# A change to a kernel

A Trainium2 kernel in Tile. Each change is traced through the code before it is run; then its result is given, and at the end why.

## The inputs

From the reference program:

~~~python
D_MODEL = 1024
BATCH = 1
SEQ = 256
DEPTH = 4
CTX_LEN = 256
GRID_W = 64
N_MIXERS = 3
N_SGU_LAYERS = (DEPTH + 2) // 3
N_RWKV_LAYERS = (DEPTH + 1) // 3
N_MLA_LAYERS = DEPTH // 3
RMS_EPS = 1e-6
SGU_WIDTH = 2 * D_MODEL
SGU_CHUNK = 128
SGU_GROUPS = 8
SGU_GROUP_W = SGU_WIDTH // SGU_GROUPS
RWKV_HEAD = 64
RWKV_WIDTH = D_MODEL
RWKV_HEADS = RWKV_WIDTH // RWKV_HEAD
RWKV_DECAY_LORA = 64
RWKV_ICLR_LORA = 64
RWKV_LN_EPS = 64e-5
RWKV_N_LERP = 6
MLA_HEADS = 16
MLA_NOPE = 128
MLA_ROPE = 64
MLA_QK_DIM = MLA_NOPE + MLA_ROPE
MLA_VDIM = 128
MLA_Q_RANK = 768
MLA_KV_RANK = 256
MLA_WIDTH = MLA_HEADS * MLA_VDIM
MLA_QBLOCK = 128
MLA_SCALE = MLA_QK_DIM ** -0.5
ROPE_BASE = 10000.0
ROPE_FREQS_PER_AXIS = MLA_ROPE // 4
kernel_name = 'hybrid_sgu_rwkv7_mla_dit_trunk'
~~~

The reference program's inputs, by name, type and shape:

~~~text
x: float32 [1, 256, 1024]
c: float32 [1, 1024]
ctx: float32 [1, 256, 1024]
c_ctx: float32 [1024]
ada_w: float32 [4, 1024, 3072]
ada_b: float32 [4, 3072]
sgu_w_in: float32 [2, 1024, 6144]
sgu_gain: float32 [2, 2048]
sgu_w_s: float32 [2, 8, 128, 128]
sgu_b_s: float32 [2, 8, 128]
sgu_w_out: float32 [2, 2048, 1024]
rwkv_mu: float32 [1, 6, 1024]
rwkv_w_in: float32 [1, 4, 1024, 1024]
rwkv_w_lora1: float32 [1, 2, 1024, 64]
rwkv_w_lora2: float32 [1, 2, 64, 1024]
rwkv_w0: float32 [1, 2, 1024]
rwkv_a_lora1: float32 [1, 2, 1024, 64]
rwkv_a_lora2: float32 [1, 2, 64, 1024]
rwkv_a0: float32 [1, 2, 1024]
rwkv_k_k: float32 [1, 1024]
rwkv_k_a: float32 [1, 1024]
rwkv_r_k: float32 [1, 16, 64]
rwkv_ln_gain: float32 [1, 1024]
rwkv_ln_bias: float32 [1, 1024]
rwkv_w_out: float32 [1, 1024, 1024]
mla_w_in: float32 [1, 1024, 3136]
mla_q_norm: float32 [1, 768]
mla_kv_norm: float32 [1, 256]
mla_w_uq: float32 [1, 768, 3072]
mla_w_ukv: float32 [1, 256, 4096]
mla_qk_gain_q: float32 [1, 192]
mla_qk_gain_k: float32 [1, 192]
mla_w_out: float32 [1, 2048, 1024]
~~~

## The kernel

This version passes the check below. Parts that the changes do not touch are left out, as marked.

~~~python
from contextlib import ExitStack
import numpy as np
import concourse.bass as bass
import concourse.tile as tile
from concourse import mybir
F32 = mybir.dt.float32
F32R = mybir.dt.float32r
AF = mybir.ActivationFunctionType
ALU = mybir.AluOpType
AX = mybir.AxisListType
PSUM = bass.MemoryType.PSUM
D = 1024
KD = 8
T = 512
# ... lines 15 to 24 left out
def layout(inp):
# ... lines 26 to 43 left out
    for c, nm in enumerate("rkvz"):
        o["rw_" + nm] = fm_tiles(a["rwkv_w_in"][0, c], 8, 2)
    o["rw_o"] = fm_tiles(a["rwkv_w_out"][0], 8, 2)
    for nm in "wa":
# ... lines 48 to 54 left out
    o["masks"] = np.tile(np.concatenate([strict, incl], 1), (2, 1))
# ... lines 56 to 83 left out
def body(tc, I, out, upto=4, dbg=None):
    nc = tc.nc
    ctx = ExitStack()
    const = ctx.enter_context(tc.tile_pool(name="const", bufs=1))
    V, S, PE = nc.vector, nc.scalar, nc.tensor
    def ps(name, tag=None):
        tag = tag or env["ps"][0][0]
        return env["pp"].tile([128, 512], F32, tag=tag, name=name, bufs=dict(env["ps"])[tag])
    def pool(stack, name, **kw):
        return stack.enter_context(tc.tile_pool(name=name, bufs=1, reuse_waits="tile", **kw))
    def act_set(name):
        tc.keep_in_program_order(S.preload_act_table_set(name))
    def interleave(*flows):
        flows = [iter(f) for f in flows]
        while flows:
            for f in list(flows):
                if next(f, flows) is flows:
                    flows.remove(f)
    env = {}
    def at(name, dtype=F32, shape=(128, 512)):
        if shape[1] <= 256 and env["nb"]:
            return env["a"].tile(list(shape), dtype, tag="b", name=name, bufs=env["nb"])
        return env["a"].tile(list(shape), dtype, tag="a", name=name, bufs=env["na"])
# ... lines 107 to 128 left out
    ident = load("ident", I["ident"], [128, 128])
# ... lines 130 to 135 left out
    def wload(src, n=2048):
# ... lines 137 to 147 left out
    S.activation(th, cond, AF.Tanh, scale=0.5)
    V.scalar_tensor_tensor(out=th, in0=th, scalar=1.0, in1=cond, op0=ALU.add, op1=ALU.mult)
    V.tensor_scalar(scp[:, :, 0:2], th, 0.5, None, ALU.mult)
    mods = [const.tile([128, 24, 2], F32, name=f"mod{i}") for i in range(4)]
    def ada_first(chunks):
        pt = ps("adaT")
        for n in chunks:
# ... lines 155 to 159 left out
            pm = ps("adap")
# ... lines 161 to 203 left out
    def sq_add(k, t0):
# ... lines 205 to 207 left out
        else:
            sq = accp.tile([128, T], F32, tag="sq", name="sq", bufs=2)
# ... lines 210 to 213 left out
    def rsqrt_bc(dst, src, scale, bias):
        S.activation(dst, src, AF.Ln, scale=scale, bias=bias)
        S.activation(dst, dst, AF.Exp, scale=-0.5)
# ... lines 217 to 222 left out
    def norm_mod(m, t0, hs):
        r = norm_rstd(t0)
        for k in range(KD):
# ... lines 226 to 229 left out
            split(h[:, t0:T], hs[k][:, :, t0:T])
    def pair(name, n=T):
        return env["a"].tile([128, 2, n], F32R, tag="p" if n == T else "a", name=name, bufs=env["npair"] if n == T else env["na"])
    def split(src, x):
        S.copy(x[:, 0], src)
        V.tensor_tensor(x[:, 1], src, x[:, 0], ALU.subtract)
# ... lines 236 to 243 left out
    def both(p, n, name="pb"):
        t = at(name, shape=(128, n))
        S.copy(t, p[:, 0:n])
        if n == 256:
            V.tensor_tensor(t, t, p[:, 256:512], ALU.add)
        return t
    def out_proj(src, sT, m, t0, sq=True, done=None):
        for o in range(KD):
            p = ps("op")
            if o % 2 == 0:
                hi, lo = wload(src[o // 2])
            for k in range(8):
                sl = slice((k * 2 + o % 2) * 128, (k * 2 + o % 2 + 1) * 128)
                mm3(p, hi[:, sl], lo[:, sl], sT[k], k == 0, k == 7)
            if t0:
                for c in range(2):
                    V.scalar_tensor_tensor(out=xT[:, o, t0:T], in0=p[:, c * 256:c * 256 + 256], scalar=m[:, 16 + o, 1:2],
                                           in1=xT[:, o, t0:T], op0=ALU.mult, op1=ALU.add)
            else:
                for c, a, b in segs(t0):
                    V.scalar_tensor_tensor(out=xT[:, o, a:b], in0=p[:, a:b], scalar=m[:, 16 + o, c:c + 1],
                                           in1=xT[:, o, a:b], op0=ALU.mult, op1=ALU.add)
            if sq:
# ... lines 267 to 269 left out
    def sgu(j, m, t0, done=None, mid=None):
        n = T - t0
        tbs = list(range(t0 // 128, 4))
        hs = [pair("hp") for _ in range(KD)]
        gain = load(f"sgu_gain{j}", I[f"sgu_gain{j}"], [128, 16])
        ws = env["a"].tile([128, 8, 128], F32, tag="ws", name="ws")
        nc.sync.dma_start(out=ws, in_=I[f"sgu_ws{j}"])
        bs = env["a"].tile([128, 8, 128], F32, tag="bs", name="bs")
        nc.sync.dma_start(out=bs, in_=I[f"sgu_bs{j}"])
# ... lines 279 to 282 left out
        norm_mod(m, t0, hs)
        ss = const.tile([128, 4, 4], F32, tag="ss", name="ss")
        v = {}
        for c in range(4):
            pv = {tb: ps("pv") for tb in tbs}
            for half in range(2):
                whi, wlo = wload(I[f"sgu_v{j}"][c * 2 + half])
                for kk in range(4):
                    k = half * 4 + kk
                    for tb in tbs:
                        sl = slice(tb * 128, tb * 128 + 128)
                        ws_ = slice(kk * 512, kk * 512 + 512)
                        PE.matmul(pv[tb], hs[k][:, 0, sl], whi[:, ws_], start=k == 0, stop=False)
                        PE.matmul(pv[tb], hs[k][:, 0, sl], wlo[:, ws_], start=False, stop=False)
                        PE.matmul(pv[tb], hs[k][:, 1, sl], whi[:, ws_], start=False, stop=k == 7)
            for tb in tbs:
                if tb % 2 == 0:
                    v2 = env["a"].tile([128, 2, T], F32, tag="p", name="v", bufs=env["npair"])
                v[c, tb] = v2[:, tb % 2, :]
                S.activation(v[c, tb], pv[tb], AF.Gelu_apprx_tanh)
                sq = at("vsq")
                S.activation(sq, v[c, tb], AF.Square, accum_out=ss[:, tb, c:c + 1])
# ... lines 305 to 307 left out
        V.tensor_reduce(out=rs[:, t0 // 128:], in_=ss[:, t0 // 128:, :], op=ALU.add, axis=AX.X)
        rsqrt_bc(rs[:, t0 // 128:], rs[:, t0 // 128:], 1.0 / 2048, eps)
# ... lines 310 to 314 left out
        for g in range(8):
            pu, pz = [], []
            for nm, dst in (("u", pu), ("z", pz)):
                whi, wlo = wload(I[f"sgu_{nm}{j}"][g])
                for b in range(2):
                    p = ps("p" + nm)
                    for k in range(KD):
                        sl = slice(k * 256 + b * 128, k * 256 + b * 128 + 128)
                        mm3(p, whi[:, sl], wlo[:, sl], hs[k][:, :, t0:T], k == 0, k == 7)
                    dst.append(both(p, 256, nm) if n == 256 else p)
            for b in range(2):
                pm = ps("pm")
                for i, tb in enumerate(tbs):
                    d0 = g * 256 + b * 128
                    PE.matmul(pm[:, i * 128:(i + 1) * 128], v[d0 // 512, tb][:, d0 % 512:d0 % 512 + 128], ws[:, g, :],
                              start=True, stop=True)
                q = g * 2 + b
                tz, gu, mx = at("tz", shape=(128, n)), at("gu", shape=(128, n)), at("mx", shape=(128, n))
                S.activation(tz, pz[b], AF.Tanh, scale=0.5)
                V.scalar_tensor_tensor(out=tz, in0=tz, scalar=1.0, in1=pz[b], op0=ALU.add, op1=ALU.mult)
                S.activation(gu, pu[b], AF.Gelu_apprx_tanh)
                V.tensor_tensor(gu, gu, tz, ALU.mult)
                V.scalar_tensor_tensor(out=mx.rearrange("p (c q) -> p c q", c=nb),
                                       in0=pm[:, 0:n].rearrange("p (c q) -> p c q", c=nb), scalar=gh[:, q:q + 1],
                                       in1=bh[:, g, None, :].to_broadcast([128, nb, 128]), op0=ALU.mult, op1=ALU.add)
# ... lines 340 to 342 left out
                sT.append(s)
            if g % 4 == 3:
                last = g == 7
                out_proj(I[f"sgu_o{j}"][4 * (g // 4):4 * (g // 4) + 4], sT, m, t0, sq=last and j == 0, done=done if last else None)
                sT = []
    KAPPA2 = 0.5 * float(np.exp(-0.5))
    def rwkv(m):
        vec = load("rw_vec", I["rw_vec"], [128, 15, 8])
        masks = load("masks", I["masks"], [128, 128])
        bd = load("bd", I["bd"], [128, 128])
        bdm = const.tile([128, 128], F32, name="bdm")
        V.tensor_scalar(bdm, bd, 1.0 / 64, None, ALU.mult)
        half = const.tile([128, 5, 8], F32, name="half")
        V.tensor_scalar(half[:, 0:4, :], vec[:, 6:10, :], 0.5, None, ALU.mult)
        V.tensor_scalar(half[:, 4, :], vec[:, 11, :], 0.5, None, ALU.mult)
        kab = const.tile([128, 8], F32, name="kab")
        V.tensor_scalar(kab, half[:, 4, :], -1.0, 1.0, ALU.mult, ALU.add)
        eps12 = const.tile([128, 1], F32, name="eps12")
        nc.gpsimd.memset(eps12, 1e-12)
        epsln = const.tile([128, 1], F32, name="epsln")
        nc.gpsimd.memset(epsln, 64e-5)
        lstack = ExitStack()
        lp = pool(lstack, "rkv", side="right")
        wl = lp.tile([128, T], F32, name="wl")
        al = lp.tile([128, T], F32, name="al")
        dp = lstack.enter_context(tc.tile_pool(name="dram", bufs=1, space=bass.MemoryType.DRAM))
        spill = {}
        hstack = ExitStack()
        with phase("1", 5, 16):
            hx = pool(hstack, "hx", side="right")
            hp, xx = [], []
            rstd = norm_rstd(0)
            for k in range(KD):
                p = hx.tile([128, 2, 258], F32, tag="hp", name="hp", bufs=8)
                nc.gpsimd.memset(p[:, :, 0:258:257], 0.0)
                t = at("t")
                V.tensor_tensor(t, xT[:, k, :], rstd, ALU.mult)
                for c in range(2):
                    S.activation(p[:, c, 1:257], t[:, c * 256:(c + 1) * 256], AF.Identity, scale=m[:, 8 + k, c:c + 1], bias=m[:, k, c:c + 1])
                x = hx.tile([128, 2, 256], F32, tag="xx", name="xx", bufs=8)
                V.tensor_tensor(x, p[:, :, 0:256], p[:, :, 2:258], ALU.add)
                V.scalar_tensor_tensor(out=x, in0=x, scalar=0.5, in1=p[:, :, 1:257], op0=ALU.mult, op1=ALU.subtract)
                hp.append(p)
                xx.append(x)
            def lerp(c):
                res = []
                for k in range(KD):
                    t = at("xs")
                    V.scalar_tensor_tensor(out=t.rearrange("p (c t) -> p c t", c=2), in0=xx[k], scalar=vec[:, c, k:k + 1],
                                           in1=hp[k][:, :, 1:257], op0=ALU.mult, op1=ALU.add)
                    x = pair("xs")
                    split(t, x)
                    res.append(x)
                return res
            def proj(src, ob, n, xs, evac):
                for o in range(n):
                    if o % ob == 0:
                        hi, lo = wload(src[o // ob], 1024 * ob)
                    p = ps("pj")
                    for k in range(KD):
                        sl = slice((k * ob + o % ob) * 128, (k * ob + o % ob + 1) * 128)
                        mm3(p, hi[:, sl], lo[:, sl], xs[k], k == 0, k == KD - 1)
                    evac(o, p)
            proj(I["rw_w1"], 1, 1, lerp(4), lambda o, p: S.activation(wl, p, AF.Tanh))
            proj(I["rw_a1"], 1, 1, lerp(5), lambda o, p: S.copy(al, p))
            def keep(nm):
                def f(o, p):
                    t = hx.tile([128, T], F32, tag="ev", name="ev", bufs=4)
                    if nm == "z":
                        S.activation(t, p, AF.Tanh, scale=0.5)
# ... lines 413 to 428 stand in the diff
        cmask = st("cmask", [128, 8, 64], 1)
        nc.gpsimd.memset(cmask, 1.0)
        nc.gpsimd.memset(cmask[:, :, 0:1], 0.0)
# ... lines 432 to 607 stand in the diff
                        q = 64 * h
                        PE.matmul(px[q:q + 32, uu * 32:uu * 32 + 32], GT[q + 32:q + 64, u, :], X[q + 32:q + 64, u, 32:64],
                                  start=True, stop=True, tile_position=(q + 32, q))
# ... lines 611 to 678 stand in the diff
                S.activation(y, y, AF.Identity, scale=vec[:, 13, o:o + 1], bias=vec[:, 14, o:o + 1])
                V.tensor_tensor(y, y, f["bonus"][pr], ALU.add)
# ... lines 681 to 695 stand in the diff
                t = at("s")
                nc.sync.dma_start(out=t, in_=spill["s", o])
                sT[o] = pair("s")
                split(t, sT[o])
            out_proj(I["rw_o"], sT, m, 0)
        lstack.close()
    def mla(m):
        with phase("2", 0, 0, 2, psum=(("pA", 4), ("pB", 4))):
            ep = env["a"]
            def tl(tag, shape, bufs, dtype=F32):
                return ep.tile(list(shape), dtype, tag=tag, name=tag, bufs=bufs)
            q256 = [128, 256]
            vec = tl("vec", [128, 12], 1)
            nc.sync.dma_start(out=vec, in_=I["ml_vec"])
            rope = tl("rope", [128, 2, 256], 1)
            nc.sync.dma_start(out=rope, in_=I["rope"])
            swap = tl("swap", [128, 128], 1)
            nc.sync.dma_start(out=swap, in_=I["swap"])
            lsc = tl("lsc", [128, 1], 1)
            nc.gpsimd.memset(lsc, float(-0.5 * np.log(192.0)))
            X = slice(256, 512)
            hs = [[None] * KD for c in range(2)]
            r = norm_rstd(0, tl("lt", [128, T], 3))
            act_set("exp_and_others")
            for k in range(KD):
                h = tl("lt", [128, T], 3)
                V.tensor_tensor(h, xT[:, k, :], r, ALU.mult)
                for c, a, b in segs(0)[::-1]:
                    hs[c][k] = tl("hx" if c else "s", [128, 2, 256], 8 if c else 16, F32R)
                    S.activation(h[:, a:b], h[:, a:b], AF.Identity, scale=m[:, 8 + k, c:c + 1], bias=m[:, k, c:c + 1])
                    split(h[:, a:b], hs[c][k])
            hx = hs[1]
            def mm256(w, ob, o, xs, dst):
                p = ps("fm", "pA")
                for k, x in enumerate(xs):
                    sl = slice((k * ob + o) * 128, (k * ob + o + 1) * 128)
                    mm3(p, w[0][:, sl], w[1][:, sl], x, k == 0, k == len(xs) - 1)
                S.copy(dst, p[:, 0:256])
                V.tensor_tensor(dst, dst, p[:, 256:512], ALU.add)
            def latent(blocks, g0, width, n, tag):
                acc = None
                for b in blocks:
                    sq = tl("lt", [128, T], 3)[:, 0:n]
                    S.activation(sq, b, AF.Square)
                    if acc is None:
                        acc = sq
                    else:
                        V.tensor_tensor(acc, acc, sq, ALU.add)
                p = ps("lss", "pB")
                PE.matmul(p[:, 0:n], ones, acc, start=True, stop=True)
                r = tl("e", [128, T], 2)[:, 0:n]
                rsqrt_bc(r, p[:, 0:n], 1.0 / width, eps)
                res = []
                for i, b in enumerate(blocks):
                    V.scalar_tensor_tensor(out=b, in0=b, scalar=vec[:, g0 + i:g0 + i + 1], in1=r, op0=ALU.mult, op1=ALU.mult)
                    x = tl(tag, [128, 2, n], len(blocks), F32R)
                    split(b, x)
                    res.append(x)
                return res
            zs = []
            for t in range(8):
                w = wload(I["ml_z"][t])
                for o in range(2):
# ... lines 759 to 761 left out
                    S.activation(tz, z, AF.Tanh, scale=0.5)
                    V.scalar_tensor_tensor(out=z, in0=tz, scalar=1.0, in1=z, op0=ALU.add, op1=ALU.mult)
                    zs.append(z)
            act_set("natural_log_exp_and_others")
            cq = []
            for t in range(3):
                w = wload(I["ml_cq"][t])
                for o in range(2):
                    if o == 0:
                        cv = tl("v", [128, 2, 256], 4)
                    cq.append(cv[:, o])
                    mm256(w, 2, o, hx, cq[-1])
            w = wload(I["ml_ckv"][0])
            ckv = []
            for o in range(2):
                ckv.append(tl("s", [128, T], 16))
                for c in range(2):
                    mm256(w, 2, o, hs[c], ckv[-1][:, c * 256:c * 256 + 256])
            w = wload(I["ml_kr"][0], 1024)
            kr = tl("s", [128, T], 16)
            for c in range(2):
                mm256(w, 1, 0, hs[c], kr[:, c * 256:c * 256 + 256])
# ... lines 784 to 786 left out
            S.activation(krs, kr[0:64], AF.Square)
            krg = tl("krg", [128, T], 1)
            S.activation(krg, kr, AF.Identity, scale=vec[:, 11:12])
            def rotate(dst, src):
                p = ps("sw", "pA")
                PE.matmul(p[:, 0:256], swap, src, start=True, stop=True)
                t = tl("t1", q256, 5)
                V.tensor_tensor(t, p[:, 0:256], rope[:, 1], ALU.mult)
                V.tensor_tensor(dst, src, rope[:, 0], ALU.mult)
                V.tensor_tensor(dst, dst, t, ALU.add)
            krr = tl("t1", q256, 5)
            rotate(krr, krg[:, X])
            V.tensor_copy(krg[:, X], krr)
            def project(g, d):
                w = wload(I["ml_kv"][g], 1792)
                kss, d["kn"], kraw = [], [], []
                d["krh"] = tl("hx", [128, T], 8)
                for hh in range(2):
                    p = ps("kn", "pA")
                    for k in range(2):
                        sl = slice(k * 256 + hh * 128, k * 256 + hh * 128 + 128)
                        mm3(p, w[0][:, sl], w[1][:, sl], ckv[k], k == 0, k == 1)
                    t = tl("hx", [128, T], 8)
                    S.copy(t, p)
                    sq = tl("lt", [128, T], 3)
                    S.activation(sq, t, AF.Square)
                    V.tensor_tensor(sq[0:64], sq[0:64], krs, ALU.add)
                    p = ps("kss", "pA")
                    PE.matmul(p, ones, sq, start=True, stop=True)
                    kss.append(p)
                    kraw.append(t)
                    yield
                d["v"] = []
                for tb in range(4):
                    if tb % 2 == 0:
                        p = ps("pv", "pA")
                        t = tl("v", [128, 2, 256], 4)
                    for k in range(2):
                        sl, ws = slice(tb * 128, tb * 128 + 128), slice(512 + k * 256, 768 + k * 256)
# ... lines 826 to 829 left out
                    if tb % 2:
                        S.copy(t.rearrange("p a b -> p (a b)"), p)
                        yield
                    d["v"].append(t[:, tb % 2])
                for hh in range(2):
                    hf = slice(64 * hh, 64 * hh + 64)
                    r = tl("lt", [128, T], 3)
                    rsqrt_bc(r, kss[hh], 1.0 / 192, eps)
                    V.scalar_tensor_tensor(out=kraw[hh], in0=kraw[hh], scalar=vec[:, 10:11], in1=r, op0=ALU.mult, op1=ALU.mult)
                    d["kn"].append(kraw[hh])
                    V.tensor_tensor(d["krh"][hf], krg[hf], r[hf], ALU.mult)
                    yield
                qo, ro, qrs = tl("qo", q256, 2), tl("qr", q256, 2), tl("t1", q256, 5)
                wq = (w[0][:, 1024:1792], w[1][:, 1024:1792])
                mm256(wq, 1, 0, cq, qo)
                S.activation(qrs, qo, AF.Square)
                S.activation(qo, qo, AF.Identity, scale=vec[:, 9:10])
                yield
                rotate(ro, qo)
                d["qo"], d["qr"], d["qn"] = qo, ro, []
                yield
                w = wload(I["ml_qn"][g], 1536)
                pq = ps("qss", "pA")
                for hh in range(2):
                    hf = slice(64 * hh, 64 * hh + 64)
                    t = tl("qn", q256, 4)
                    mm256(w, 2, hh, cq, t)
                    sq = tl("t1", q256, 5)
                    S.activation(sq, t, AF.Square)
                    V.tensor_tensor(sq[hf], sq[hf], qrs[hf], ALU.add)
                    for qb in range(2):
                        PE.matmul(pq[:, hh * 2 + qb:hh * 2 + qb + 1], sq[:, qb * 128:qb * 128 + 128], ones[:, 0:1], start=True, stop=True)
                    S.activation(t, t, AF.Identity, scale=vec[:, 8:9])
                    d["qn"].append(t)
                    yield
                rq = tl("rq", [128, 4], 2)
                S.activation(rq, pq[:, 0:4], AF.Ln, scale=1.0 / 192, bias=eps)
                S.activation(rq, rq, AF.Exp, scale=-0.5, bias=lsc)
                d["rq"] = rq
                yield
            sT = []
            def attend(g, d):
                rq = d["rq"]
                for hh in range(2):
                    hf = slice(64 * hh, 64 * hh + 64)
                    pT = tl("pT", [128, 4, 256], 2)
                    pt = []
                    for qb in range(2):
                        qs = slice(qb * 128, qb * 128 + 128)
                        j = hh * 2 + qb
                        p = ps("sc", "pB")
# ... lines 881 to 889 left out
                        dg = tl("dg", [128, 128], 3)
# ... lines 891 to 908 left out
            nxt = {}
            interleave(project(0, nxt))
            for g in range(8):
                cur, nxt = nxt, {}
# ... lines 913 to 950 left out
~~~

## The check

Each version is built for the chip and then run in the instruction-level simulator with its race detector on. The run must end, and the outputs must be finite and agree with the reference within bounds. A version can fail by a data race, a semaphore race, a deadlock, NaN or inf, wrong values, a read of memory that it has not written, or a refusal by the build. The simulator fills memory that was never written with NaN and refuses most reads of bytes that still belong to an earlier tile. Tile gives a tile its slot at its first write; tiles of one tag take their slots in the order in which the code first writes them, while other ready work may be reordered; a deadlock over slots is found when the kernel is built.

## Change 1, to the kernel above

~~~diff
--- before.py
+++ after.py
@@ -413,16 +413,27 @@
                         V.scalar_tensor_tensor(out=t, in0=t, scalar=1.0, in1=p, op0=ALU.add, op1=ALU.mult)
                     else:
                         S.copy(t, p)
+                    if nm == "k":
+                        kk, sq = at("kk"), at("kksq")
+                        S.activation(kk, p, AF.Identity, scale=vec[:, 10, o:o + 1])
+                        S.activation(sq, kk, AF.Square)
+                        q = ps("kks")
+                        PE.matmul(q, bd, sq, start=True, stop=True)
+                        rsqrt_bc(sq, q, 1.0, eps12)
+                        V.tensor_tensor(kk, kk, sq, ALU.mult)
+                        spill["kk", o] = dp.tile([128, T], F32, name=f"kk{o}")
+                        nc.sync.dma_start(out=spill["kk", o], in_=kk)
                     spill[nm, o] = dp.tile([128, T], F32, name=f"{nm}{o}")
                     nc.sync.dma_start(out=spill[nm, o], in_=t)
                 return f
+            act_set("natural_log_exp_and_others")
             for c, nm in ((1, "k"), (0, "r"), (2, "v"), (3, "z")):
                 proj(I["rw_" + nm], 2, 8, lerp(c), keep(nm))
             hstack.close()
         sT = [None] * KD
         sstack = ExitStack()
         sp = pool(sstack, "scan")
-        env["ps"] = (("ps", 8),)
+        env["ps"] = (("f", 2), ("s", 2), ("t", 1), ("c", 3))
         env["pp"] = pool(sstack, "pscan", space=PSUM)
         def st(tag, shape, bufs, dtype=F32):
             return sp.tile(list(shape), dtype, tag=tag, name=tag, bufs=bufs)
@@ -432,176 +443,134 @@
         Pt = [st(f"P{i}", [128, 8, 65], 1) for i in range(2)]
         for p in Pt:
             nc.gpsimd.memset(p[:, :, 0:1], 1.0)
-        Xb = [st(f"X{i}", [128, 32, 64], 1) for i in range(1)]
-        for x in Xb:
-            for h in range(2):
-                nc.gpsimd.memset(x[64 * h + 32:64 * h + 64, :, 0:32], 0.0)
         def rev(t, n):
             v = t.rearrange("p (s t) -> p s t", s=2)
             return v[:, :, ::-1] if n else v
         def seg(t):
             return t.rearrange("p (s t) -> p s t", s=2)
-        NF, NU = 15, 28
-        def features(g, f, pr):
-            w2 = {}
-            for nm in "wa":
-                w2[nm] = st("w2" + nm, [128, 128], 2)
-                nc.sync.dma_start(out=w2[nm], in_=I[f"rw_{nm}2"][:, (g * 2 + pr) * 128:(g * 2 + pr + 1) * 128])
-            def fetch(nm, o):
-                t = st("f", [128, T], NF)
-                nc.sync.dma_start(out=t, in_=spill[nm, o])
-                return t
-            o = g * 2 + pr
-            fs = slice(0, 128)
-            ko, ro, vo = fetch("k", o), fetch("r", o), fetch("v", o)
-            kk = st("f", [128, T], NF)
-            S.activation(kk, ko, AF.Identity, scale=vec[:, 10, o:o + 1])
-            sq = st("f", [128, T], NF)
-            S.activation(sq, kk, AF.Square)
-            p = ps("kks")
-            PE.matmul(p, bd, sq, start=True, stop=True)
-            rsqrt_bc(sq, p, 1.0, eps12)
-            V.tensor_tensor(kk, kk, sq, ALU.mult)
-            kd = []
-            for n in range(2):
-                lane = n * 2 + pr
-                pw, pa = ps("pw"), ps("pa")
-                PE.matmul(pw, w2["w"][64 * n:64 * n + 64, fs], wl[64 * n:64 * n + 64, :], start=True, stop=True)
-                PE.matmul(pa, w2["a"][64 * n:64 * n + 64, fs], al[64 * n:64 * n + 64, :], start=True, stop=True)
-                tw, ta = st("f", [128, T], NF), st("f", [128, T], NF)
-                S.activation(rev(tw, n), seg(pw), AF.Tanh, scale=0.5, bias=half[:, n, o:o + 1])
-                S.activation(rev(ta, n), seg(pa), AF.Tanh, scale=0.5, bias=half[:, 2 + n, o:o + 1])
-                V.tensor_scalar(tw, tw, 1.0, None, ALU.add)
-                c = st("f", [128, T], NF)
-                V.tensor_tensor_scan(c, cmask.rearrange("p c t -> p (c t)"), tw, 0.0, ALU.mult, ALU.add)
-                P = Pt[n]
-                S.activation(P[:, :, 1:65], c.rearrange("p (c t) -> p c t", c=8), AF.Exp, scale=-KAPPA2)
-                S.activation(c, c, AF.Exp, scale=KAPPA2)
-                nc.gpsimd.tensor_copy(f["PC"][:, lane, :], P[:, :, 64])
-                ar = st("AR", [128, 8, 2, 64], 5)
-                c8 = lambda x: x.rearrange("p (c t) -> p c t", c=8)
-                ar4 = ar.rearrange("p (s c) a t -> p s c a t", s=2)
-                P4 = P.rearrange("p (s c) t -> p s c t", s=2)
-                def r4(x):
-                    return rev(x, n).rearrange("p s (c t) -> p s c t", c=4)
-                for sgm in range(2):
-                    V.tensor_tensor(ar4[:, sgm, :, 0, :], r4(kk)[:, sgm], P4[:, sgm, :, 0:64], ALU.mult)
-                    V.tensor_tensor(ar4[:, sgm, :, 1, :], r4(ro)[:, sgm], P4[:, sgm, :, 1:65], ALU.mult)
-                f["AR"][lane] = ar
-                B, K = st("f", [128, T], NF), st("f", [128, T], NF)
-                V.scalar_tensor_tensor(out=seg(B), in0=seg(ta), scalar=1.0, in1=rev(kk, n), op0=ALU.add, op1=ALU.mult)
-                V.scalar_tensor_tensor(out=B, in0=B, scalar=-0.5, in1=c, op0=ALU.mult, op1=ALU.mult)
-                S.activation(ta, ta, AF.Identity, scale=half[:, 4, o:o + 1], bias=kab[:, o:o + 1])
-                V.tensor_tensor(seg(ta), seg(ta), rev(ko, n), ALU.mult)
-                V.tensor_tensor(K, ta, c, ALU.mult)
-                kd.append(ta)
-                f["B"][lane], f["K"][lane] = B, K
-                if n == 0:
-                    f["v"][lane] = vo
-                else:
-                    vr = st("f", [128, T], NF)
-                    S.copy(seg(vr), rev(vo, 1))
-                    f["v"][lane] = vr
-            V.tensor_tensor(seg(kd[0]), seg(kd[0]), rev(kd[1], 1), ALU.add)
-            V.scalar_tensor_tensor(out=kd[0], in0=kd[0], scalar=vec[:, 12, o:o + 1], in1=ro, op0=ALU.mult, op1=ALU.mult)
-            p = ps("bon")
-            PE.matmul(p, bd, kd[0], start=True, stop=True)
-            b = st("bonus", [128, T], 2)
-            V.tensor_tensor(b, p, vo, ALU.mult)
-            f["bonus"][pr] = b
-        def scores(f, sc, pr):
-            EA, ER, BK, UV, H0 = sc
-            lanes = [pr, 2 + pr]
-            for i2 in range(4):
-                ER[pr, i2] = st("u", [128, 2, 2, 2, 64], NU)
-                UV[pr, i2] = st("u", [128, 2, 2, 2, 64], NU)
-                pv = ps("pv")
-                pv4 = pv[:, 0:256].rearrange("p (i n k) -> p i n k", i=2, n=2)
-                pe = [ps("pe") for h in range(2)]
-                pe5 = [p.rearrange("p (i n a t) -> p i n a t", i=2, n=2, a=2) for p in pe]
-                for ii in range(2):
-                    i = i2 * 2 + ii
-                    ts = slice(i * 64, i * 64 + 64)
-                    for n, l in enumerate(lanes):
-                        for kind in range(2):
-                            for h in range(2):
-                                hs, os_ = slice(64 * h, 64 * h + 64), slice(64 - 64 * h, 128 - 64 * h)
-                                src = f["BK"[kind]][l]
-                                PE.matmul(pe5[h][(hs, os_)[kind], ii, n], src[hs, ts], f["AR"][l][hs, i, :, :], start=True, stop=True)
+        NF = 9
+        H = [slice(0, 64), slice(64, 128)]
+        def features(g, f):
+            for pr in range(2):
+                o = g * 2 + pr
+                w2 = {}
+                for nm in "wa":
+                    w2[nm] = st("w2" + nm, [128, 128], 2)
+                    nc.sync.dma_start(out=w2[nm], in_=I[f"rw_{nm}2"][:, o * 128:(o + 1) * 128])
+                def fetch(nm, tag="f", n=NF):
+                    t = st(tag, [128, T], n)
+                    nc.sync.dma_start(out=t, in_=spill[nm, o])
+                    return t
+                ko, ro, kk, vo = fetch("k"), fetch("r"), fetch("kk"), fetch("v", "v", 6)
+                kd = []
+                for n in range(2):
+                    lane = n * 2 + pr
+                    pw = ps("pw", "f")
+                    PE.matmul(pw, w2["w"][H[n], :], wl[H[n], :], start=True, stop=True)
+                    tw = st("f", [128, T], NF)
+                    S.activation(rev(tw, n), seg(pw), AF.Tanh, scale=0.5, bias=half[:, n, o:o + 1])
+                    nc.gpsimd.tensor_scalar(tw, tw, 1.0, None, ALU.add)
+                    pa = ps("pa", "f")
+                    PE.matmul(pa, w2["a"][H[n], :], al[H[n], :], start=True, stop=True)
+                    ta = st("f", [128, T], NF)
+                    S.activation(rev(ta, n), seg(pa), AF.Tanh, scale=0.5, bias=half[:, 2 + n, o:o + 1])
+                    yield
+                    c = st("f", [128, T], NF)
+                    c8 = c.rearrange("p (c t) -> p c t", c=8)
+                    V.tensor_tensor_scan(c, cmask.rearrange("p c t -> p (c t)"), tw, 0.0, ALU.mult, ALU.add)
+                    P = Pt[n]
+                    S.activation(P[:, :, 1:65], c8, AF.Exp, scale=-KAPPA2)
+                    S.activation(c, c, AF.Exp, scale=KAPPA2)
+                    nc.gpsimd.tensor_copy(f["PC"][:, lane, :], P[:, :, 64])
+                    yield
+                    def r4(x):
+                        return rev(x, n).rearrange("p s (c t) -> p s c t", c=4)
+                    for sg in range(2):
+                        ar = st("AR", [128, 4, 2, 64], 12)
+                        V.tensor_tensor(ar[:, :, 0, :], r4(kk)[:, sg], P[:, sg * 4:sg * 4 + 4, 0:64], ALU.mult)
+                        V.tensor_tensor(ar[:, :, 1, :], r4(ro)[:, sg], P[:, sg * 4:sg * 4 + 4, 1:65], ALU.mult)
+                        f["AR"][lane, sg] = ar
+                    yield
+                    b = tw
+                    V.scalar_tensor_tensor(out=seg(b), in0=seg(ta), scalar=1.0, in1=rev(kk, n), op0=ALU.add, op1=ALU.mult)
+                    S.activation(ta, ta, AF.Identity, scale=half[:, 4, o:o + 1], bias=kab[:, o:o + 1])
+                    yield
+                    V.tensor_tensor(seg(ta), seg(ta), rev(ko, n), ALU.mult)
+                    kd.append(ta)
+                    b4, c4, k4 = (x.rearrange("p (s c t) -> p s c t", s=2, c=4) for x in (b, c, ta))
+                    for sg in range(2):
+                        bk = st("BK", [128, 4, 2, 64], 12)
                         for h in range(2):
-                            hs, os_ = slice(64 * h, 64 * h + 64), slice(64 - 64 * h, 128 - 64 * h)
-                            PE.matmul(pv4[os_, ii, n], f["v"][l][hs, ts], ident[hs, hs], start=True, stop=True)
-                for h in range(2):
-                    ea = EA[h].rearrange("p (i n r) t -> p i n r t", n=2, r=2)
-                    mk = lambda a: masks[:, None, a * 64:a * 64 + 64].to_broadcast([128, 2, 64])
-                    for ii in range(2):
-                        V.tensor_tensor(ea[:, i2 * 2 + ii, :, pr, :], pe5[h][:, ii, :, 0, :], mk(0), ALU.mult)
-                    V.tensor_tensor(ER[pr, i2][:, h].rearrange("p i n t -> p (i n) t"),
-                                    pe5[h][:, :, :, 1, :].rearrange("p i n t -> p (i n) t"),
-                                    masks[:, None, 64:128].to_broadcast([128, 4, 64]), ALU.mult)
-                S.copy(UV[pr, i2][64:128, 0], pv4[64:128])
-                S.copy(UV[pr, i2][0:64, 1], pv4[0:64])
-            for i4 in range(2):
-                pt = [ps("pbk") for h in range(2)]
-                pt4 = [p.rearrange("p (i n k) -> p i n k", i=4, n=2) for p in pt]
-                for ii in range(4):
-                    ts = slice((i4 * 4 + ii) * 64, (i4 * 4 + ii) * 64 + 64)
-                    for n, l in enumerate(lanes):
-                        for kind in range(2):
-                            for h in range(2):
-                                hs, os_ = slice(64 * h, 64 * h + 64), slice(64 - 64 * h, 128 - 64 * h)
-                                PE.matmul(pt4[h][(hs, os_)[kind], ii, n], f["BK"[kind]][l][hs, ts], ident[hs, hs], start=True, stop=True)
-                for h in range(2):
-                    BK[pr, h, i4] = st("u", [128, 4, 2, 64], NU)
-                    S.copy(BK[pr, h, i4], pt4[h])
-                ph = ps("ph")
-                ph4 = ph.rearrange("p (i n k) -> p i n k", i=4, n=2)
-                for ii in range(4):
-                    i = i4 * 4 + ii
-                    for n, l in enumerate(lanes):
+                            nc.gpsimd.tensor_tensor(bk[H[h], :, h, :], k4[H[h], sg], c4[H[h], sg], ALU.mult)
+                            V.scalar_tensor_tensor(out=bk[H[h], :, 1 - h, :], in0=b4[H[h], sg], scalar=-0.5, in1=c4[H[h], sg],
+                                                   op0=ALU.mult, op1=ALU.mult)
+                        f["BK"][lane, sg] = bk
+                    if n == 0:
+                        f["v"][lane] = vo
+                    else:
+                        vr = st("v", [128, T], 6)
+                        S.copy(seg(vr), rev(vo, 1))
+                        f["v"][lane] = vr
+                    yield
+                    pn = ps("nab", "f")
+                    for i in range(8):
                         for h in range(2):
-                            hs, os_ = slice(64 * h, 64 * h + 64), slice(64 - 64 * h, 128 - 64 * h)
-                            PE.matmul(ph4[hs, ii, n], EA[h][os_, i * 4 + l, :], UV[pr, i // 2][os_, h, i % 2, n], start=True, stop=True)
-                H0[pr, i4] = st("u", [128, 4, 2, 64], NU)
-                S.copy(H0[pr, i4], ph4)
-        def inverse(g, EA):
+                            bk, ar = f["BK"][lane, i // 4], f["AR"][lane, i // 4]
+                            PE.matmul(pn[H[h], i * 64:i * 64 + 64], bk[H[h], i % 4, 1 - h, :], ar[H[h], i % 4, 0, :], start=True, stop=True)
+                    S.copy(f["X"][:, lane * 8:lane * 8 + 8, :], pn.rearrange("p (i t) -> p i t", i=8))
+                    yield
+                V.tensor_tensor(seg(kd[0]), seg(kd[0]), rev(kd[1], 1), ALU.add)
+                V.scalar_tensor_tensor(out=kd[0], in0=kd[0], scalar=vec[:, 12, o:o + 1], in1=ro, op0=ALU.mult, op1=ALU.mult)
+                p = ps("bon", "f")
+                PE.matmul(p, bd, kd[0], start=True, stop=True)
+                b = st("bonus", [128, T], 3)
+                V.tensor_tensor(b, p, vo, ALU.mult)
+                f["bonus"][pr] = b
+                yield
+        def inverse(f):
+            X = f["X"]
             Dm = st("Dm", [128, 32, 32], 1)
             Tm = st("Tm", [128, 32, 32], 1)
             tmp = st("tmp", [128, 256], 1)
+            nc.gpsimd.memset(Tm, 0.0)
+            nc.gpsimd.memset(Tm.rearrange("p t s -> p (t s)")[:, 0:1024:33], 1.0)
             for h in range(2):
                 for hf in range(2):
                     q = 64 * h + 32 * hf
-                    V.transpose(Dm[q:q + 32], EA[h][q:q + 32, :, 32 * hf:32 * hf + 32].rearrange("p u t -> p t u"))
-            V.tensor_copy(Tm, Dm)
-            dg = Tm.rearrange("p t s -> p (t s)")[:, 0:1024:33]
-            V.tensor_scalar(dg, dg, 1.0, None, ALU.add)
-            for s in range(1, 31):
-                n = 31 - s
-                tv = tmp[:, 0:n * s].rearrange("p (t j) -> p t j", t=n)
-                V.tensor_tensor(tv, Dm[:, s + 1:32, s:s + 1].to_broadcast([128, n, s]),
-                                Tm[:, s:s + 1, 0:s].to_broadcast([128, n, s]), ALU.mult)
-                V.tensor_tensor(Tm[:, s + 1:32, 0:s], Tm[:, s + 1:32, 0:s], tv, ALU.add)
-            X = Xb[0]
+                    V.transpose(Dm[q:q + 32], X[q:q + 32, :, 32 * hf:32 * hf + 32].rearrange("p u t -> p t u"))
+                nc.gpsimd.memset(X[64 * h + 32:64 * h + 64, :, 0:32], 0.0)
+            yield
+            for s in range(31):
+                n, c = 31 - s, s + 1
+                tv = tmp[:, 0:n * c].rearrange("p (t j) -> p t j", t=n)
+                V.tensor_tensor(tv, Dm[:, c:32, s:c].to_broadcast([128, n, c]), Tm[:, s:c, 0:c].to_broadcast([128, n, c]), ALU.mult)
+                V.tensor_tensor(Tm[:, c:32, 0:c], Tm[:, c:32, 0:c], tv, ALU.add)
+                if s % 2:
+                    yield
             T11 = st("T11", [128, 32, 32], 1)
+            for h in range(2):
+                q = 64 * h
+                V.transpose(T11[q:q + 32].rearrange("p u s -> p s u"), Tm[q:q + 32].rearrange("p t s -> p s t"))
+            yield
             for h in range(2):
                 for hf in range(2):
                     q = 64 * h + 32 * hf
                     V.transpose(X[q:q + 32, :, 32 * hf:32 * hf + 32].rearrange("p u t -> p t u"), Tm[q:q + 32])
-                q = 64 * h
-                V.transpose(T11[q:q + 32].rearrange("p u s -> p s u"), Tm[q:q + 32].rearrange("p t s -> p s t"))
+                yield
             GT = st("Dm", [128, 32, 32], 1)
             for b in range(2):
-                pg = ps("pg")
+                pg = ps("pg", "f")
                 for uu in range(16):
                     u = b * 16 + uu
                     for h in range(2):
                         q = 64 * h
-                        PE.matmul(pg[q + 32:q + 64, uu * 32:uu * 32 + 32], EA[h][q:q + 32, u, 32:64], T11[q:q + 32, u, :],
+                        PE.matmul(pg[q + 32:q + 64, uu * 32:uu * 32 + 32], X[q:q + 32, u, 32:64], T11[q:q + 32, u, :],
                                   start=True, stop=True, tile_position=(q, q + 32))
                 for h in range(2):
                     q = 64 * h + 32
                     S.copy(GT[q:q + 32, b * 16:b * 16 + 16, :], pg[q:q + 32, :].rearrange("p (u s) -> p u s", u=16))
-                px = ps("px")
+                yield
+                px = ps("px", "f")
                 for uu in range(16):
                     u = b * 16 + uu
                     for h in range(2):
@@ -611,68 +580,114 @@
                 for h in range(2):
                     q = 64 * h
                     S.copy(X[q:q + 32, b * 16:b * 16 + 16, 32:64], px[q:q + 32, :].rearrange("p (u s) -> p u s", u=16))
-            return X
-        def chain(g, f, sc, X):
-            EA, ER, BK, UV, H0 = sc
-            Y = st("Y", [128, 4, T], 1)
-            Sst = [None, None]
+                yield
+        mask4 = masks[:, None, :].to_broadcast([128, 4, 128])
+        def operands(f, i2, d):
+            for pr in range(2):
+                pe = [ps("pe", "s") for h in range(2)]
+                for ii in range(2):
+                    i = i2 * 2 + ii
+                    for n in range(2):
+                        l = n * 2 + pr
+                        for h in range(2):
+                            j = ii * 2 + n
+                            bk, ar = f["BK"][l, i // 4], f["AR"][l, i // 4]
+                            PE.matmul(pe[h][:, j * 128:j * 128 + 128], bk[H[h], i % 4, :, :], ar[H[h], i % 4, :, :], start=True, stop=True)
+                for h in range(2):
+                    e = st("E", [128, 2, 2, 2, 64], 8)
+                    V.tensor_tensor(e.rearrange("p i n a t -> p (i n) (a t)"), pe[h].rearrange("p (j t) -> p j t", j=4), mask4, ALU.mult)
+                    d["E", pr, h] = e
+                yield
+            uv = d["uv"] = st("UV", [128, 2, 2, 4, 64], 2)
+            pv = ps("pv", "t")
+            for l in range(4):
+                PE.matmul(pv[:, l * 128:l * 128 + 128], f["v"][l][:, i2 * 128:i2 * 128 + 128], ident, start=True, stop=True)
+            pv4 = pv.rearrange("p (l h v) -> p l h v", l=4, h=2)
+            for ii in range(2):
+                for h in range(2):
+                    S.copy(uv[H[h], h, ii], pv4[H[ii], :, h, :])
+            yield
+            d["bk"] = st("BKT", [128, 2, 4, 2, 64], 2)
+            for ii in range(2):
+                i = i2 * 2 + ii
+                pb = ps("pbk", "t")
+                for l in range(4):
+                    PE.matmul(pb[:, l * 128:l * 128 + 128], f["BK"][l, i // 4][:, i % 4, :, :], ident, start=True, stop=True)
+                S.copy(d["bk"][:, ii].rearrange("p l h k -> p (l h k)"), pb)
+                yield
+        def chain(f, Y):
+            X = f["X"]
+            s0 = None
+            nxt = {}
+            yield from operands(f, 0, nxt)
+            LH = [(l, h) for l in range(4) for h in range(2)]
             for i in range(8):
                 i2, ii = i // 2, i % 2
-                for pr in range(2):
-                    lanes = [pr, 2 + pr]
-                    h0 = H0[pr, i // 4][:, i % 4]
-                    s0 = Sst[pr]
-                    p2 = lambda nm: ps(nm)[:, 0:128].rearrange("p (n v) -> p n v", n=2)
-                    heads = [(n, l, h, slice(64 * h, 64 * h + 64)) for n, l in enumerate(lanes) for h in range(2)]
-                    uv, bk, er = UV[pr, i2], [BK[pr, h, i // 4] for h in range(2)], ER[pr, i2]
+                if ii == 0:
+                    d, nxt = nxt, {}
+                    ahead = operands(f, i2 + 1, nxt) if i2 < 3 else iter(())
+                e = lambda l, h: d["E", l % 2, h][:, ii, l // 2]
+                uv, bk = d["uv"], d["bk"]
+                q4 = lambda p: p[:, 0:256].rearrange("p (l v) -> p l v", l=4)
+                pz = q4(ps("pz", "c"))
+                for l, h in LH:
+                    PE.matmul(pz[H[h], l], e(l, h)[H[h], 0, :], uv[H[h], h, ii, l], start=True, stop=s0 is None)
                     if s0 is not None:
-                        pz = p2("pz")
-                        for n, l, h, hs in heads:
-                            PE.matmul(pz[hs, n], f["AR"][l][hs, i, 0, :], s0[hs, n], start=True, stop=True)
-                        Z = st("Z", [128, 2, 64], 4)
-                        V.tensor_tensor(Z, pz, h0, ALU.add)
+                        PE.matmul(pz[H[h], l], f["AR"][l, i // 4][H[h], i % 4, 0, :], s0[H[h], l], start=False, stop=True)
+                Z = st("Z", [128, 4, 64], 2)
+                V.tensor_copy(Z, pz)
+                next(ahead, None)
+                yield
+                pu = q4(ps("pu", "c"))
+                for l, h in LH:
+                    PE.matmul(pu[H[1 - h], l], X[H[h], l * 8 + i, :], Z[H[h], l], start=True, stop=True)
+                S.copy(uv[H[1], 0, ii], pu[H[1]])
+                V.tensor_copy(uv[H[0], 1, ii], pu[H[0]])
+                next(ahead, None)
+                yield
+                if i < 7:
+                    pd = q4(ps("pd", "c"))
+                    for l, h in LH:
+                        PE.matmul(pd[H[h], l], bk[:, ii, l, h, :], uv[:, h, ii, l], start=True, stop=True)
+                    sn = st("S", [128, 4, 64], 3)
+                    pcb = f["PC"][:, :, i:i + 1].to_broadcast([128, 4, 64])
+                    if s0 is not None:
+                        V.tensor_tensor(sn, pd, s0, ALU.add)
+                        V.tensor_tensor(sn, sn, pcb, ALU.mult)
                     else:
-                        Z = h0
-                    pu = p2("pu")
-                    for n, l, h, hs in heads:
-                        PE.matmul(pu[hs, n], X[hs, i * 4 + l, :], Z[hs, n], start=True, stop=True)
-                    S.copy(uv[0:64, 0, ii], pu[0:64])
-                    V.tensor_copy(uv[64:128, 1, ii], pu[64:128])
-                    if i < 7:
-                        pd = p2("pd")
-                        for n, l, h, hs in heads:
-                            PE.matmul(pd[hs, n], bk[h][:, i % 4, n], uv[:, h, ii, n], start=True, stop=True)
-                        Sn = st("S", [128, 2, 64], 6)
-                        pcb = f["PC"].rearrange("p (n r) c -> p n r c", n=2)[:, :, pr, i:i + 1].to_broadcast([128, 2, 64])
-                        if s0 is not None:
-                            V.tensor_tensor(Sn, pd, s0, ALU.add)
-                            V.tensor_tensor(Sn, Sn, pcb, ALU.mult)
-                        else:
-                            V.tensor_tensor(Sn, pd, pcb, ALU.mult)
-                    py = [ps("py")[:, 0:64] for n in range(2)]
+                        V.tensor_tensor(sn, pd, pcb, ALU.mult)
+                next(ahead, None)
+                yield
+                py = q4(ps("py", "c"))
+                for l, h in LH:
                     if s0 is not None:
-                        for n, l, h, hs in heads:
-                            PE.matmul(py[n][hs], s0[hs, n], f["AR"][l][hs, i, 1, :], start=True, stop=False)
-                    for n, l, h, hs in heads:
-                        PE.matmul(py[n][hs], uv[:, h, ii, n], er[:, h, ii, n], start=s0 is None, stop=True)
-                    for n, l in enumerate(lanes):
-                        S.copy(Y[:, l, i * 64:i * 64 + 64], py[n])
-                    if i < 7:
-                        Sst[pr] = Sn
-            return Y
+                        PE.matmul(py[H[h], l], s0[H[h], l], f["AR"][l, i // 4][H[h], i % 4, 1, :], start=True, stop=False)
+                    PE.matmul(py[H[h], l], uv[:, h, ii, l], e(l, h)[:, 1, :], start=s0 is None, stop=True)
+                S.copy(Y.rearrange("p l (i t) -> p l i t", i=8)[:, :, i, :], py)
+                if i < 7:
+                    s0 = sn
+                next(ahead, None)
+                yield
         def finish(g, f, Y):
+            ys, zs = [], []
             for pr in range(2):
                 o = g * 2 + pr
-                z = st("fin", [128, T], 3)
+                z = st("fin", [128, T], 4)
                 nc.sync.dma_start(out=z, in_=spill["z", o])
-                y = st("fin", [128, T], 3)
+                y = st("fin", [128, T], 4)
                 V.tensor_tensor(seg(y), seg(Y[:, pr, :]), rev(Y[:, 2 + pr, :], 1), ALU.add)
-                pm = ps("pmean")
+                pm = ps("pmean", "f")
                 PE.matmul(pm, bdm, y, start=True, stop=True)
                 V.tensor_tensor(y, y, pm, ALU.subtract)
-                sq = st("fin", [128, T], 3)
+                ys.append(y)
+                zs.append(z)
+                yield
+            for pr in range(2):
+                o = g * 2 + pr
+                y, z = ys[pr], zs[pr]
+                sq = st("f", [128, T], NF)
                 S.activation(sq, y, AF.Square)
-                pq = ps("pvar")
+                pq = ps("pvar", "f")
                 PE.matmul(pq, bdm, sq, start=True, stop=True)
                 rsqrt_bc(sq, pq, 1.0, epsln)
                 V.tensor_tensor(y, y, sq, ALU.mult)
@@ -681,15 +696,20 @@
                 V.scalar_tensor_tensor(out=y, in0=y, scalar=0.5, in1=z, op0=ALU.mult, op1=ALU.mult)
                 spill["s", o] = dp.tile([128, T], F32, name=f"s{o}")
                 nc.sync.dma_start(out=spill["s", o], in_=y)
+                yield
+        def prepare(g, f):
+            f.update(AR={}, BK={}, v={}, bonus={}, PC=st("PC", [128, 4, 8], 2), X=st("X", [128, 32, 64], 2))
+            yield from features(g, f)
+            yield from inverse(f)
+        nxt = {}
+        interleave(prepare(0, nxt))
+        last = ()
         for g in range(4):
-            f = {"AR": [None] * 4, "B": [None] * 4, "K": [None] * 4, "PC": st("PC", [128, 4, 8], 2), "bonus": [None] * 2, "v": [None] * 4}
-            sc = ([st("EA", [128, 32, 64], 2) for h in range(2)], {}, {}, {}, {})
-            for pr in range(2):
-                features(g, f, pr)
-                scores(f, sc, pr)
-            X = inverse(g, sc[0])
-            Y = chain(g, f, sc, X)
-            finish(g, f, Y)
+            f, nxt = nxt, {}
+            Y = st("Y", [128, 4, T], 1)
+            interleave(chain(f, Y), prepare(g + 1, nxt) if g < 3 else (), last)
+            last = finish(g, f, Y)
+        interleave(last)
         sstack.close()
         with phase("1o", 6, 8):
             for o in range(KD):
~~~

### Trace

1. Hunks in order.
 - Phase 1: `keep` gains a normalised `kk`, two `at` tiles (tag "a"), one PSUM tile and eight DRAM tiles `kk{o}`. An `act_set` is added before the four projections.
 - PSUM: `env["ps"]` becomes f 2, s 2, t 1, c 3.
 - Features: generator form, NF 15 to 9. AR splits into halves (12 slots), B and K merge into "BK" (12), "v" has 6, "bonus" 3, and X is filled by "nab".
 - Inverse: works on `f["X"]`, with `Tm` starting from the identity.
 - Scores become `operands` (E 8, UV 2, BKT 2). `chain` handles four lanes at once. `finish` runs one group late. The group loop interleaves three flows.

2. Names in phase 1. `eps12`, `bd` and `vec` are written before `phase("1", ...)`. The name `kk{o}` differs from `k{o}`. `spill["kk", o]` is written for o 0..7 and read by `fetch("kk")` with o = g*2+pr, 0..7. The arithmetic (scale, square, `bd` matmul, `rsqrt_bc` with `eps12`, multiply) is the removed block's, with `p` in place of its copy `ko`; both hold the k projection. The `act_set` only chooses a table. Tanh under "z" needs a set containing it, and the Trainium skill's page on ScalarE activation LUTs says the compiler back end places a load before every activation that needs one.

3. PSUM banks: 2+2+1+3 = 8, one 2 KiB bank each. Every scan-phase `ps` call names a tag in the tuple. This fits.

4. SBUF in the scan pool. Old: f 30, u 56, AR 20, EA 16, X 8, Dm/Tm/T11 12, Y 8, bonus 4, fin 6, Z 2, S 3 = 165 KiB. New: f 18, v 12, AR 24, BK 24, X 16, E 16, UV 8, BKT 8, the three inverse tiles 12, Y 8, bonus 6, fin 8, Z 2, S 3 = 165 KiB. The rest is unchanged, so there is no growth.

5. Is the missing mask on "nab" a fault? `pn` is copied unmasked into X, entry [s, t]. `Dm[u,t,s]` takes the diagonal blocks, and the loop reads `Dm[:, c:32, s:c]`, only t > s. At s=0, n=31, c=1: T[t,0] += D[t,0]. At s=15: 16*16 = 256 fills `tmp` exactly. At s=30, n=1, c=31: 31 elements. `Tm` starts from zero plus ones at stride 33 (0..1023, 32 entries), so its upper part is zero. The off-diagonal block with rows 0–31 and columns 32–63 is wholly strict. Its mirror is cleared by `memset(X[64 * h + 32:64 * h + 64, :, 0:32], 0.0)`. Both diagonal blocks are overwritten from `Tm`. No unmasked value survives.

6. Order of X reads and overwrites. `pg` for b=0 reads X[.., 0:16, 32:64] in the upper rows; only afterwards does the `px` copy overwrite those same u. b=1 touches 16:32. `T11` comes from `Tm`. GT reuses tag "Dm" (one slot), and Dm's last read is in the loop above. The index `lane * 8 + i` written equals `l * 8 + i` read in `pu`.

7. BK layout. For h=0, slot 0 is K and slot 1 is B; for h=1 the reverse. `pe[h]` therefore has K scores on H[h] and B scores on H[1-h]. `uv` has V at H[h] (copied from `pv4[H[ii], :, h, :]`) and U at H[1-h]: `uv[H[1], 0, ii]` and `uv[H[0], 1, ii]`, matching `pu[H[1 - h], l]`. The transposed `pb` has (slot, time) on partitions and (l, h, k) on columns, so `bk[:, ii, l, h, :]` pairs with `uv[:, h, ii, l]`. All 128 partitions are written before `pd`. `e(l,h)` uses l%2 for pr and l//2 for n, which agrees with lane = n*2+pr. The copy moving H[0] to H[1] starts at 0 or 64; the Trainium skill's VectorE page tracks input and output start quadrants separately, and no printed rule forbids it on ScalarE.

8. Accumulation in one bank. In `pz`, four lanes share a bank and each start clears its quadrants' bits. Per (l,h) the order is start matmul, then the accumulating one, then the next l. If the scheduler hoisted l=1's start above l=0's state matmul, which waits for `sn`, the l=0 sum would be overwritten. Tile's bank tracker puts same-bank TensorE instructions of one tensor in queue order, so each pair stays together. `py` has the same shape, its pair adjacent. At i=0, s0 is None: single matmuls with start and stop.

9. Row tiles. The Trainium skill's PSUM page forbids different row tiles writing one bank × quadrant at once. `pn` and `pz`: rows H[h] to H[h]. `pu`: rows H[h] to H[1-h] only. `pe`: one bank per h. `py`: 64 rows, then all 128, sharing rows and ordered. No two disjoint row tiles meet in a quadrant.

10. Slots, counted in rounds. Chain segments: 5 for operands, then 4 per i, 37 in all. Features: 6 per n, 13 per pr, 26.
 - AR: 8 live from g, 4 new by round 9; the thirteenth is first written in round 16 while sg 0 of g is read until i=3's `py` (segment 21). The write must be delayed, but the chain up to there uses only tags s, t, c, E, UV, BKT, Z, S and Y, none of prepare's. No cycle.
 - BK: half 0 is last read by operands(1), near round 10; the thirteenth comes in round 18.
 - v: the seventh (pr 1) waits for operands(3), in the chain alone.
 - E, UV and BKT hold exactly two i2 blocks; the older one dies at `py` of the odd i, before the next `ahead` starts.
 - "f": 7 live in n=1, at most 9, and finish's `sq` lands when 6 are live.

11. Bonus, three slots. In iteration g the two of g live until finish(g), which runs in iteration g+1. pr 0 of g+1 takes the third; pr 1 (round 26) is the fourth. Its write waits for finish(g), holding one PSUM "f" slot (`bon`) and `vo`. Does finish(g) need that slot? It needs `pmean` and `pvar`, queued after nab, pg, px and the next pw and pa. All of these can pass through the other "f" slot, and none reads bonus. SBUF "f" tiles of g+1 are released by the `bon` matmul, not by the bonus write. Finish then reads `f["bonus"][pr]`, a slot frees, and the write goes. It is tight, but without a cycle, given that slots come from a free pool.

12. Y has one slot: chain(g+1) first writes it in segment 9, finish(g) reads it in rounds 1 and 2 and depends on nothing in that chain. fin has 4 slots for 4 tiles. X and PC have two groups each.

13. New GpSimd work (`tw`, `bk`, memsets) has only SBUF operands. VectorE's two SBUF inputs share start partitions in the `bk` lines. `b = tw` is written after the scan read it.

14. Weighing: algebra, layout, banks and space all close. The riskiest access is the fourth bonus tile; the release at `V.tensor_tensor(y, y, f["bonus"][pr], ALU.add)` closes it, reachable through the second "f" bank. Next is `pz`, closed by the bank order. A pass is expected, with a slot deadlock as the leading alternative.

Verdict before the run: it passes the check (chance of passing: 80 in 100).

### Result

The version passed the check.

## Why change 1 passed

A near version produced NaN or inf:

~~~text
NonfiniteError: dt.float32@fin_5934_set:[[512, 128], [1, 512]]_acted has 1699 nonfinite elements, 2.59246826171875%
~~~

From that version to this one:

~~~diff
--- before.py
+++ after.py
@@ -533,4 +533,6 @@
             Tm = st("Tm", [128, 32, 32], 1)
             tmp = st("tmp", [128, 256], 1)
+            nc.gpsimd.memset(Tm, 0.0)
+            nc.gpsimd.memset(Tm.rearrange("p t s -> p (t s)")[:, 0:1024:33], 1.0)
             for h in range(2):
                 for hf in range(2):
@@ -539,13 +541,9 @@
                 nc.gpsimd.memset(X[64 * h + 32:64 * h + 64, :, 0:32], 0.0)
             yield
-            V.tensor_copy(Tm, Dm)
-            dg = Tm.rearrange("p t s -> p (t s)")[:, 0:1024:33]
-            V.tensor_scalar(dg, dg, 1.0, None, ALU.add)
-            for s in range(1, 31):
-                n = 31 - s
-                tv = tmp[:, 0:n * s].rearrange("p (t j) -> p t j", t=n)
-                V.tensor_tensor(tv, Dm[:, s + 1:32, s:s + 1].to_broadcast([128, n, s]),
-                                Tm[:, s:s + 1, 0:s].to_broadcast([128, n, s]), ALU.mult)
-                V.tensor_tensor(Tm[:, s + 1:32, 0:s], Tm[:, s + 1:32, 0:s], tv, ALU.add)
+            for s in range(31):
+                n, c = 31 - s, s + 1
+                tv = tmp[:, 0:n * c].rearrange("p (t j) -> p t j", t=n)
+                V.tensor_tensor(tv, Dm[:, c:32, s:c].to_broadcast([128, n, c]), Tm[:, s:c, 0:c].to_broadcast([128, n, c]), ALU.mult)
+                V.tensor_tensor(Tm[:, c:32, 0:c], Tm[:, c:32, 0:c], tv, ALU.add)
                 if s % 2:
                     yield
~~~

The riskiest place is X. `S.copy(f["X"][:, lane * 8:lane * 8 + 8, :], pn.rearrange("p (i t) -> p i t", i=8))` stores raw products, with diagonal and anti-causal entries. The earlier kernel multiplied them by `mk(0)`, the strict mask, so `V.tensor_copy(Tm, Dm)` copied only zeros there.

The near version kept that copy on unmasked data. Its loop read only the lower part, so the lower part of `Tm` was right. The copied diagonal (plus 1.0) and upper triangle stayed in `Tm`, and the transposes carried them into `T11` and X. Chunk solutions were then wrong. The state likely grew through `chain` until the check counted the 1699 nonfinite elements of the message, under the name of a `fin` tile; the overflowing instruction is not named.

Here `nc.gpsimd.memset(Tm, 0.0)` and the stride-33 memset of 1.0 supply the identity. The loop starts at s = 0, since the first column is no longer copied, and reads `Dm[:, c:32, s:c]`, rows t > s only. Whatever stands above the diagonal never enters. The mirror block is cleared by `nc.gpsimd.memset(X[64 * h + 32:64 * h + 64, :, 0:32], 0.0)`.

The deciding rule comes from the code: the inverse of a unit-triangular matrix must be built from strictly lower entries alone.

On a chip. No chip run of this version is shown, and a pass in the simulator leaves that open.

The trace in hindsight. Step 5 decided it: it asked whether the missing mask on "nab" mattered and closed it with `Dm[:, c:32, s:c]` and the two memsets, the very lines in which the near version differs. Its counts hold: 31 - 15 = 16 rows by 16 columns fill the 256 elements of `tmp`.

Step 14 ranked the fourth bonus tile above the mask; the build settles that doubt, since no slot deadlock was found. Step 11 rested on its reading of slot release from a free pool. Step 3 counted only scan-phase banks. The phase 1 PSUM tags for `ps("kks")` are in left-out lines, and the pass settles that they suffice under the checker.

To carry over. When a change drops a mask from a stored matrix, list every later reader of it, whole-tile copies included, and check that each one uses only the entries that the mask used to keep, or that the other entries are cleared or overwritten before it reads them, or are never read from the copy it makes.
